# A change to a kernel

A Trainium2 kernel in Tile. Each change is traced through the code before it is run; then its result is given, and at the end why.

## The inputs

From the reference program:

~~~python
D_MODEL = 1024
BATCH = 1
SEQ = 1024
DEPTH = 1
NSA_HEADS = 8
NSA_KV_HEADS = 2
HEAD_DIM = 64
CMP_BLOCK = 32
CMP_STRIDE = 16
CMP_HIDDEN = 256
SEL_BLOCK = 64
N_SEL = 16
WINDOW = 512
Q_BLOCK = 64
FORCE_BONUS = 1e3
NEG_INF = -1e30
ROPE_THETA = 500000.0
ROPE_DIM = HEAD_DIM // 4
SSM_WIDTH = D_MODEL // 2
SSM_GROUP = 16
SSM_GROUPS = SSM_WIDTH // SSM_GROUP
SSM_STATE = 64
D_FF = 4 * D_MODEL
EPS = 1e-6
NSA_WIDTH = NSA_HEADS * HEAD_DIM
KV_WIDTH = NSA_KV_HEADS * HEAD_DIM
SPLITS = (NSA_WIDTH, 6 * KV_WIDTH, 3 * NSA_HEADS, SSM_WIDTH, 2 * D_MODEL)
IN_WIDTH = sum(SPLITS)
kernel_name = "hybrid_nsa_s5_gated_block"
~~~

The reference program's inputs, by name, type and shape:

~~~text
x: float32 [1, 1024, 1024]
norm_mix_g: float32 [1, 1024]
w_in: float32 [1, 1024, 3864]
cmp_pe: float32 [1, 32, 64]
cmp_k_w1: float32 [1, 2048, 256]
cmp_k_w2: float32 [1, 256, 64]
cmp_v_w1: float32 [1, 2048, 256]
cmp_v_w2: float32 [1, 256, 64]
ssm_lam_re: float32 [1, 32, 64]
ssm_lam_im: float32 [1, 32, 64]
ssm_log_step: float32 [1, 32]
ssm_b_re: float32 [1, 32, 64, 16]
ssm_b_im: float32 [1, 32, 64, 16]
ssm_c_re: float32 [1, 32, 16, 64]
ssm_c_im: float32 [1, 32, 16, 64]
ssm_d: float32 [1, 512]
w_attn_branch: float32 [1, 512, 1024]
w_ssm_val: float32 [1, 512, 1024]
w_ssm_gate: float32 [1, 512, 1024]
w_out: float32 [1, 1024, 1024]
norm_mlp_g: float32 [1, 1024]
w_up: float32 [1, 1024, 4096]
w_down: float32 [1, 4096, 1024]
norm_final_g: float32 [1024]
~~~

## The kernel

This version passes the check below.

~~~python
import math
from contextlib import ExitStack
import numpy as np
import concourse.bass as bass
import concourse.tile as tile
from concourse import mybir
from concourse.masks import make_identity
from concourse._compat import with_exitstack
F32 = mybir.dt.float32
F32R = mybir.dt.float32r
AF = mybir.ActivationFunctionType
ALU = mybir.AluOpType
AX = mybir.AxisListType
PSUM = bass.MemoryType.PSUM
DRAM = bass.MemoryType.DRAM
P = 128
S = 1024
D = 1024
NB = 8
KD = 8
NG = 32
QW = 524
NEG = -1e30
EPS = 1e-6
GELU_C = math.sqrt(2.0 / math.pi)
INV2PI = 1.0 / (2.0 * math.pi)
MAGIC = 12582912.0
PI2 = (6.28125, 1.9350051879882812e-3, 3.0199159819567529e-7)
PI_LO = 3.1415925
def f32(ap):
    return ap.bitcast(F32)
@with_exitstack
def hybrid_block(ctx: ExitStack, tc: tile.TileContext, a: dict, out: bass.AP, dbg=None):
    nc = tc.nc
    V, A, G, T = nc.vector, nc.scalar, nc.gpsimd, nc.tensor
    cpool = ctx.enter_context(tc.tile_pool(name="cpool", bufs=1))
    dram = ctx.enter_context(tc.tile_pool(name="scratch", bufs=1, space=DRAM))
    oppool = ctx.enter_context(tc.tile_pool(name="oppool", bufs=8))
    ident = cpool.tile([P, P], F32, name="ident")
    make_identity(nc, ident)
    identr = cpool.tile([P, P], F32R, name="identr")
    V.tensor_copy(identr, ident)
    g_mix = cpool.tile([P, KD], F32, name="g_mix")
    g_mlp = cpool.tile([P, KD], F32, name="g_mlp")
    neghalf = cpool.tile([P, 1], F32, name="neghalf")
    G.memset(neghalf, -0.5)
    def dtile(shape, name):
        return dram.tile(list(shape), F32, name=name)
    u_d = [dtile([P, 8, P], f"u_d{i}") for i in range(4)]
    y_d = [dtile([8, P, P], f"y_d{i}") for i in range(4)]
    kv_d = [dtile([P, 2, 512], f"kv_d{i}") for i in range(2)]
    qkv_d = [[dtile([P, QW], f"qkv_d{g}_{b}") for b in range(NB)] for g in range(2)]
    at_d = [dtile([P, S], f"at_d{i}") for i in range(4)]
    mg_d = [dtile([P, S], f"mg_d{i}") for i in range(16)]
    sb_d = [dtile([P, S], f"sb_d{i}") for i in range(8)]
    def operand(name):
        return oppool.tile([P, 2, S], F32R, name=name, tag="opT")
    def weights(pool, src, n, hi=None, lo=None):
        raw = pool.tile([P, n], F32, name="raw", tag="raw", bufs=nbuf[0])
        nc.sync.dma_start(raw, src)
        w = pool.tile([P, 2, n], F32R, name="w", tag="w", bufs=nbuf[1])
        (hi or A.copy)(w[:, 0, :], raw)
        (lo or V.tensor_tensor)(w[:, 1, :], raw, f32(w[:, 0, :]), op=ALU.subtract)
        return w
    def mm3(ps, pairs, first=True, last=True):
        n = len(pairs)
        for i, (wh, wl, xh, xl) in enumerate(pairs):
            T.matmul(ps, lhsT=wh, rhs=xh, start=first and i == 0, stop=False)
            T.matmul(ps, lhsT=wl, rhs=xh, start=False, stop=False)
            T.matmul(ps, lhsT=wh, rhs=xl, start=False, stop=last and i == n - 1)
    def rms_rows(pool, xb, jtag, jb):
        junk = pool.tile([P, D], F32, name="junk", tag=jtag, bufs=jb)
        ss = pool.tile([P, 2], F32, name="ss", tag="ss")
        A.activation(junk, xb, AF.Square, accum_out=ss[:, 0:1])
        V.tensor_scalar(ss[:, 1:2], ss[:, 0:1], 1.0 / D, EPS, op0=ALU.mult, op1=ALU.add)
        rstd = pool.tile([P, 1], F32, name="rstd", tag="rstd")
        G.tensor_tensor(rstd, ss[:, 1:2], neghalf, op=ALU.pow)
        return rstd
    def transpose_norm(pool, ppool, xs4, gain, dst, half):
        for k in range(KD):
            pt = ppool.tile([P, 512], F32, name="pt", tag="d")
            for j in range(4):
                T.transpose(pt[:, j * P:(j + 1) * P], xs4[j][:, k * P:(k + 1) * P], ident)
            sl = slice(half * 512, half * 512 + 512)
            A.activation(dst[k][:, 0, sl], pt, AF.Copy, scale=gain[:, k:k + 1])
            V.scalar_tensor_tensor(dst[k][:, 1, sl], pt, gain[:, k:k + 1], f32(dst[k][:, 0, sl]),
                                   op0=ALU.mult, op1=ALU.subtract)
    kvc = cpool.tile([P, 2, 2, 64], F32R, name="kvc")
    vcc = cpool.tile([64, 2, 2, 64], F32R, name="vcc")
    wp_ctx = ExitStack()
    wpool = wp_ctx.enter_context(tc.tile_pool(name="wpool", bufs=1))
    nbuf = [2, 4]
    hT = [operand(f"hT{k}") for k in range(KD)]
    with ExitStack() as st1:
        dps = st1.enter_context(tc.tile_pool(name="dps", bufs=3, space=PSUM))
        sps = st1.enter_context(tc.tile_pool(name="sps", bufs=5, space=PSUM))
        sp = st1.enter_context(tc.tile_pool(name="sp", bufs=1))
        tp = st1.enter_context(tc.tile_pool(name="tp", bufs=2))
        nc.sync.dma_start(g_mix, a["g_mix"])
        nc.sync.dma_start(g_mlp, a["g_mlp"])
        for half in range(2):
            xs4 = []
            for j in range(4):
                xb = tp.tile([P, D], F32, name="xb", tag="pb", bufs=10)
                nc.sync.dma_start(xb, a["x"][(half * 4 + j) * P:(half * 4 + j + 1) * P, :])
                rstd = rms_rows(tp, xb, "t4", 2)
                xs = tp.tile([P, D], F32, name="xs", tag="pb", bufs=10)
                V.tensor_scalar(xs, xb, rstd, None, op0=ALU.mult)
                xs4.append(xs)
            transpose_norm(tp, dps, xs4, g_mix, hT, half)
        def sc(name, n=NG):
            return sp.tile([P, n], F32, name=name)
        lre, lim, lst = sc("lre"), sc("lim"), sc("lst")
        nc.scalar.dma_start(lre, a["lam_re"])
        nc.scalar.dma_start(lim, a["lam_im"])
        nc.scalar.dma_start(lst, a["log_step"])
        bX, bY = (tp.tile([P, 512], F32, name=n, tag="pb", bufs=10) for n in ("bX", "bY"))
        cR, cI = (sc(n, 512) for n in ("cR", "cI"))
        nc.scalar.dma_start(bX, a["b_ri"])
        nc.scalar.dma_start(bY, a["b_ir"])
        nc.scalar.dma_start(cR, a["c_re"])
        nc.scalar.dma_start(cI, a["c_im"])
        dT = sp.tile([16, NG], F32, name="dT")
        nc.scalar.dma_start(dT, a["d_skip"])
        cidx = sp.tile([P, P], F32, name="cidx")
        G.iota(cidx, pattern=[[1, P]], base=0, channel_multiplier=0, allow_small_or_imprecise_dtypes=True)
        def tt(o, x, y, op):
            V.tensor_tensor(o, x, y, op=op)
        def reduce_angle(y, x, n):
            V.tensor_scalar(n, x, INV2PI, MAGIC, op0=ALU.mult, op1=ALU.add)
            V.tensor_scalar(n, n, -MAGIC, None, op0=ALU.add)
            V.scalar_tensor_tensor(y, n, -PI2[0], x, op0=ALU.mult, op1=ALU.add)
            V.scalar_tensor_tensor(y, n, -PI2[1], y, op0=ALU.mult, op1=ALU.add)
            V.scalar_tensor_tensor(y, n, -PI2[2], y, op0=ALU.mult, op1=ALU.add)
            V.tensor_scalar(y, y, PI_LO, -PI_LO, op0=ALU.min, op1=ALU.max)
        step, la, th, nn, sn, cs1, tmp, tmp2 = (sc(n) for n in ("step", "la", "th", "nn", "sn", "cs1", "tmp", "tmp2"))
        A.activation(step, lst, AF.Exp)
        tt(la, lre, step, ALU.mult)
        tt(th, lim, step, ALU.mult)
        reduce_angle(th, th, nn)
        A.activation(sn, th, AF.Sin)
        A.activation(tmp, th, AF.Sin, scale=0.5)
        tt(tmp, tmp, tmp, ALU.mult)
        V.tensor_scalar(cs1, tmp, -2.0, None, op0=ALU.mult)
        em = sc("em")
        V.tensor_scalar(tmp, la, 1.0 / 64.0, None, op0=ALU.mult)
        V.tensor_scalar(em, tmp, 1.0 / 720.0, 1.0 / 120.0, op0=ALU.mult, op1=ALU.add)
        for cf in (1.0 / 24.0, 1.0 / 6.0, 0.5, 1.0):
            tt(em, em, tmp, ALU.mult)
            V.tensor_scalar(em, em, cf, None, op0=ALU.add)
        tt(em, em, tmp, ALU.mult)
        for _ in range(6):
            V.scalar_tensor_tensor(em, em, 2.0, em, op0=ALU.add, op1=ALU.mult)
        er, rr, phi = sc("er"), sc("rr"), sc("phi")
        V.tensor_scalar(er, em, 1.0, None, op0=ALU.add)
        tt(rr, er, er, ALU.mult)
        tt(rr, rr, rr, ALU.mult)
        tt(rr, rr, rr, ALU.mult)
        V.tensor_scalar(phi, th, 8.0, None, op0=ALU.mult)
        reduce_angle(phi, phi, nn)
        pr = sp.tile([P, 9, NG], F32, name="pr")
        pi = sp.tile([P, 9, NG], F32, name="pi")
        G.memset(pr[:, 0, :], 1.0)
        G.memset(pi[:, 0, :], 0.0)
        qre, qim = sc("qre"), sc("qim")
        V.scalar_tensor_tensor(qre, cs1, 1.0, em, op0=ALU.add, op1=ALU.mult)
        tt(qre, qre, cs1, ALU.add)
        tt(qim, er, sn, ALU.mult)
        V.tensor_scalar(pr[:, 1, :], qre, 1.0, None, op0=ALU.add)
        V.tensor_copy(pi[:, 1, :], qim)
        for t in range(2, 9):
            tt(tmp, pr[:, t - 1, :], pr[:, 1, :], ALU.mult)
            tt(tmp2, pi[:, t - 1, :], pi[:, 1, :], ALU.mult)
            tt(pr[:, t, :], tmp, tmp2, ALU.subtract)
            tt(tmp, pr[:, t - 1, :], pi[:, 1, :], ALU.mult)
            tt(tmp2, pi[:, t - 1, :], pr[:, 1, :], ALU.mult)
            tt(pi[:, t, :], tmp, tmp2, ALU.add)
        den, fre, fim, frs, fis = (sc(n) for n in ("den", "fre", "fim", "frs", "fis"))
        tt(den, lre, lre, ALU.mult)
        tt(tmp, lim, lim, ALU.mult)
        tt(den, den, tmp, ALU.add)
        V.reciprocal(den, den)
        tt(fre, qre, lre, ALU.mult)
        tt(tmp, qim, lim, ALU.mult)
        tt(fre, fre, tmp, ALU.add)
        tt(fre, fre, den, ALU.mult)
        tt(fim, qim, lre, ALU.mult)
        tt(tmp, qre, lim, ALU.mult)
        tt(fim, fim, tmp, ALU.subtract)
        tt(fim, fim, den, ALU.mult)
        lo, hi = slice(0, 64), slice(64, 128)
        V.tensor_scalar(frs[lo], fre[lo], -1.0, None, op0=ALU.mult)
        V.tensor_copy(frs[hi], fre[hi])
        V.tensor_scalar(fis[lo], fim[lo], -1.0, None, op0=ALU.mult)
        V.tensor_copy(fis[hi], fim[hi])
        B1 = sp.tile([P, NG, 16], F32, name="B1")
        B2 = sp.tile([P, NG, 16], F32, name="B2")
        bt_ = tp.tile([P, NG, 16], F32, name="bt_", tag="t4")
        def bc(x):
            return x.unsqueeze(2).to_broadcast([P, NG, 16])
        bX3 = bX.rearrange("p (g c) -> p g c", c=16)
        bY3 = bY.rearrange("p (g c) -> p g c", c=16)
        tt(B1, bX3, bc(fre), ALU.mult)
        tt(bt_, bY3, bc(fis), ALU.mult)
        tt(B1, B1, bt_, ALU.add)
        tt(B2, bY3, bc(frs), ALU.mult)
        tt(bt_, bX3, bc(fim), ALU.mult)
        tt(B2, B2, bt_, ALU.subtract)
        a1 = sp.tile([P, 9, NG], F32, name="a1")
        a2 = sp.tile([P, 9, NG], F32, name="a2")
        V.tensor_copy(a1[lo], pr[lo])
        V.tensor_scalar(a1[hi], pi[hi], -1.0, None, op0=ALU.mult)
        V.tensor_scalar(a2[lo], pi[lo], -1.0, None, op0=ALU.mult)
        V.tensor_scalar(a2[hi], pr[hi], -1.0, None, op0=ALU.mult)
        rvr = sp.tile([P, 8, NG], F32, name="rvr")
        rvi = sp.tile([P, 8, NG], F32, name="rvi")
        for t in range(8):
            G.tensor_copy(rvr[:, 7 - t, :], pr[:, t, :])
            G.tensor_copy(rvi[:, 7 - t, :], pi[:, t, :])
        cR3 = cR.rearrange("p (g c) -> p g c", c=16)
        cI3 = cI.rearrange("p (g c) -> p g c", c=16)
        ddiag = sp.tile([16, NG, 16], F32, name="ddiag")
        V.tensor_tensor(ddiag, dT.unsqueeze(2).to_broadcast([16, NG, 16]),
                        ident[0:16, 0:16].unsqueeze(1).to_broadcast([16, NG, 16]), op=ALU.mult)
        def u_unit(i):
            w = weights(wpool, a["w_u"][i], S)
            ust = tp.tile([P, 8, P], F32, name="ust", tag="ust", bufs=1)
            for h in range(2):
                ps = dps.tile([P, 512], F32, name="ps_u", tag="d")
                mm3(ps, [(w[:, 0, k * P:(k + 1) * P], w[:, 1, k * P:(k + 1) * P],
                          hT[k][:, 0, h * 512:h * 512 + 512], hT[k][:, 1, h * 512:h * 512 + 512]) for k in range(KD)])
                A.copy(ust[:, :, h * 64:h * 64 + 64], ps.rearrange("p (c s) -> p s c", s=8))
            nc.sync.dma_start(u_d[i], ust)
        def kv_unit(i):
            w = weights(wpool, a["w_kvc"][i], S)
            kst = tp.tile([P, 2, 512], F32, name="kst", tag="ust", bufs=1)
            for h in range(2):
                ps = dps.tile([P, 512], F32, name="ps_k", tag="d")
                mm3(ps, [(w[:, 0, k * P:(k + 1) * P], w[:, 1, k * P:(k + 1) * P],
                          hT[k][:, 0, h * 512:h * 512 + 512], hT[k][:, 1, h * 512:h * 512 + 512]) for k in range(KD)])
                A.copy(kst[:, :, h * 256:h * 256 + 256], ps.rearrange("p (m r) -> p r m", r=2))
            nc.sync.dma_start(kv_d[i], kst)
        def qkv_group(g):
            ws = [weights(wpool, a["w_qkv"][g, j], 2 * QW) for j in range(4)]
            for b in range(NB):
                stg = tp.tile([P, QW], F32, name="stg", tag="stg")
                ps0 = dps.tile([P, 262], F32, name="ps_a", tag="d")
                ps1 = dps.tile([P, 262], F32, name="ps_b", tag="d")
                for k in range(KD):
                    w = ws[k // 2]
                    o = (k % 2) * QW
                    xh, xl = hT[k][:, 0, b * P:(b + 1) * P], hT[k][:, 1, b * P:(b + 1) * P]
                    f, l = k == 0, k == KD - 1
                    for c, ps in ((0, ps0), (262, ps1)):
                        wh, wl = w[:, 0, o + c:o + c + 262], w[:, 1, o + c:o + c + 262]
                        T.matmul(ps, lhsT=xh, rhs=wh, start=f, stop=False)
                        T.matmul(ps, lhsT=xh, rhs=wl, start=False, stop=False)
                        T.matmul(ps, lhsT=xl, rhs=wh, start=False, stop=l)
                A.copy(stg[:, 0:262], ps0)
                A.copy(stg[:, 262:524], ps1)
                nc.sync.dma_start(qkv_d[g][b], stg)
        def s5_prep(bt):
            gs = slice(bt * 8, bt * 8 + 8)
            x = tp.tile([P, 8, P], F32, name="ang", tag="t4")
            V.tensor_tensor(x, phi[:, gs].unsqueeze(2).to_broadcast([P, 8, P]),
                            cidx.unsqueeze(1).to_broadcast([P, 8, P]), op=ALU.mult)
            n = tp.tile([P, 8, P], F32, name="angn", tag="t4")
            reduce_angle(x, x, n)
            sinT = tp.tile([P, 8, P], F32, name="sinT", tag="pb", bufs=10)
            cosT = tp.tile([P, 8, P], F32, name="cosT", tag="pb", bufs=10)
            A.activation(sinT, x, AF.Sin)
            A.activation(n, x, AF.Sin, scale=0.5)
            V.tensor_tensor(n, n, n, op=ALU.mult)
            V.tensor_scalar(cosT, n, -2.0, 1.0, op0=ALU.mult, op1=ALU.add)
            def c4(c3):
                return c3[:, gs, :].unsqueeze(2).to_broadcast([P, 8, 9, 16])
            def p4(t3, n=9):
                return t3[:, :, gs].rearrange("p t g -> p g t").unsqueeze(3).to_broadcast([P, 8, n, 16])
            vv = tp.tile([P, 8, 9, 16], F32, name="vv", tag="vv", bufs=1)
            vt = tp.tile([P, 8, 9, 16], F32, name="vt", tag="t4")
            V.tensor_tensor(vv, c4(cR3), p4(a1), op=ALU.mult)
            V.tensor_tensor(vt, c4(cI3), p4(a2), op=ALU.mult)
            V.tensor_tensor(vv, vv, vt, op=ALU.add)
            vw = tp.tile([P, 8, 8, 16], F32, name="vw", tag="pb", bufs=10)
            A.copy(vw[0:64], vv[64:128, :, 1:9, :])
            A.activation(vw[64:128], vv[0:64, :, 1:9, :], AF.Copy, scale=-1.0)
            def r4(t3):
                return t3[:, :, gs].rearrange("p t g -> p g t").unsqueeze(2).to_broadcast([P, 8, 16, 8])
            wq = tp.tile([P, 8, 16, 8], F32, name="wq", tag="t4")
            wq2 = tp.tile([P, 8, 16, 8], F32, name="wq2", tag="t4")
            V.tensor_tensor(wq, B1[:, gs, :].unsqueeze(3).to_broadcast([P, 8, 16, 8]), r4(rvr), op=ALU.mult)
            V.tensor_tensor(wq2, B2[:, gs, :].unsqueeze(3).to_broadcast([P, 8, 16, 8]), r4(rvi), op=ALU.mult)
            V.tensor_tensor(wq, wq, wq2, op=ALU.add)
            w1 = tp.tile([P, 8, P], F32, name="w1s", tag="pb", bufs=10)
            w2 = tp.tile([P, 8, P], F32, name="w2s", tag="pb", bufs=10)
            for h in range(2):
                pw = sps.tile([P, 4, P], F32, name="pw", tag="s")
                for j in range(4):
                    T.transpose(pw[:, j, :], wq[:, h * 4 + j, :, :].rearrange("p c s -> p (c s)"), ident)
                hs = slice(h * 4, h * 4 + 4)
                A.copy(w1[:, hs, :], pw)
                A.copy(w2[:, hs, 0:64], pw[:, :, 64:128])
                A.activation(w2[:, hs, 64:128], pw[:, :, 0:64], AF.Copy, scale=-1.0)
            krow = tp.tile([16, 8, 8, 16], F32, name="krow", tag="pb", bufs=10)
            for h in range(2):
                pk = sps.tile([16, 4, P], F32, name="pk", tag="s")
                for j in range(4):
                    g = h * 4 + j
                    T.matmul(pk[:, j, :], lhsT=B1[:, bt * 8 + g, :],
                             rhs=vv[:, g, 0:8, :].rearrange("p t c -> p (t c)"), start=True, stop=True)
                A.copy(krow[:, h * 4:h * 4 + 4, :, :], pk.rearrange("p g (t c) -> p g t c", c=16))
            V.tensor_tensor(krow[:, :, 0, :], krow[:, :, 0, :], ddiag[:, gs, :], op=ALU.add)
            tz = tp.tile([P, 8, 8, 16], F32, name="tz", tag="pb", bufs=10)
            G.memset(tz, 0.0)
            tzv = tz.rearrange("(i s) g t c -> i s g t c", s=8)
            for s in range(8):
                nc.gpsimd.dma_start(tzv[:, s, :, s:8, :], krow[:, :, 0:8 - s, :])
            return sinT, cosT, vv, vw, w1, w2, tz
        def s5_main(bt, tabs):
            sinT, cosT, vv, vw, w1, w2, tz = tabs
            U = tp.tile([P, 8, P], F32, name="U", tag="pb", bufs=10)
            nc.sync.dma_start(U, u_d[bt].rearrange("(g i) s c -> (i s) g c", i=16))
            cG = tp.tile([P, 8, P + 1], F32, name="cG", tag="pb", bufs=10)
            sG = tp.tile([P, 8, P + 1], F32, name="sG", tag="pb", bufs=10)
            G.memset(cG[:, :, 0:1], 0.0)
            G.memset(sG[:, :, 0:1], 0.0)
            for h in range(2):
                hs = slice(h * 4, h * 4 + 4)
                p1 = sps.tile([P, 4, P], F32, name="p1", tag="s")
                p2 = sps.tile([P, 4, P], F32, name="p2", tag="s")
                for j in range(4):
                    g = h * 4 + j
                    T.matmul(p1[:, j, :], lhsT=w1[:, g, :], rhs=U[:, g, :], start=True, stop=True)
                    T.matmul(p2[:, j, :], lhsT=w2[:, g, :], rhs=U[:, g, :], start=True, stop=True)
                x1 = tp.tile([P, 4, P], F32, name="x1", tag="t2", bufs=3)
                x2 = tp.tile([P, 4, P], F32, name="x2", tag="t2", bufs=3)
                V.tensor_tensor(x1, p1, cosT[:, hs, :], op=ALU.mult)
                V.tensor_tensor(x2, p2, sinT[:, hs, :], op=ALU.mult)
                V.tensor_tensor(x1, x1, x2, op=ALU.add)
                gg = tp.tile([P, 4, P], F32, name="gg", tag="t2", bufs=3)
                for j in range(4):
                    g = bt * 8 + h * 4 + j
                    V.tensor_tensor_scan(gg[:, j, :], rr[:, g:g + 1].to_broadcast([P, P]), x1[:, j, :], 0.0,
                                         op0=ALU.mult, op1=ALU.add)
                V.tensor_tensor(cG[:, hs, 1:P + 1], gg, cosT[:, hs, :], op=ALU.mult)
                V.tensor_tensor(sG[:, hs, 1:P + 1], gg, sinT[:, hs, :], op=ALU.mult)
                py = sps.tile([P, 4, P], F32, name="py", tag="s")
                for j in range(4):
                    g = h * 4 + j
                    T.matmul(py[:, j, :], lhsT=tz[:, g, :, :].rearrange("p t c -> p (t c)"), rhs=U[:, g, :],
                             start=True, stop=False)
                    T.matmul(py[:, j, :], lhsT=vv[:, g, 1:9, :].rearrange("p t c -> p (t c)"), rhs=cG[:, g, 0:P],
                             start=False, stop=False)
                    T.matmul(py[:, j, :], lhsT=vw[:, g, :, :].rearrange("p t c -> p (t c)"), rhs=sG[:, g, 0:P],
                             start=False, stop=True)
                ysb = gelu(tp, py, [P, 4, P], "t2", 3)
                nc.sync.dma_start(y_d[bt][hs].rearrange("g p c -> p g c"), ysb)
        def gelu(pool, ps, shape, tag, bufs):
            y = pool.tile(shape, F32, name="gy", tag=tag, bufs=bufs)
            z = pool.tile(shape, F32, name="gz", tag=tag, bufs=bufs)
            A.copy(y, ps)
            V.tensor_tensor(z, y, y, op=ALU.mult)
            V.tensor_scalar(z, z, 0.044715, 1.0, op0=ALU.mult, op1=ALU.add)
            V.tensor_tensor(z, z, y, op=ALU.mult)
            A.activation(z, z, AF.Tanh, scale=GELU_C)
            V.scalar_tensor_tensor(z, z, 1.0, y, op0=ALU.add, op1=ALU.mult)
            V.tensor_scalar(z, z, 0.5, None, op0=ALU.mult)
            return z
        def compress(i):
            kc2 = tp.tile([P, 2, 512], F32, name="kc2", tag="t4")
            for r in range(2):
                nc.sync.dma_start(kc2[r * 64:(r + 1) * 64], kv_d[i][:, r, :].rearrange("(g d) m -> d g m", g=2))
            xj = tp.tile([P, 16, 2, 64], F32, name="xj", tag="xj", bufs=1)
            G.memset(xj[:, :, :, 63:64], 0.0)
            for g in range(2):
                for jh in range(2):
                    src = kc2[:, g, jh * 8:jh * 8 + 504].rearrange("p (n j) -> p j n", j=8)
                    V.tensor_tensor(xj[:, jh * 8:jh * 8 + 8, g, 0:63], src,
                                    pe2[:, jh * 8:jh * 8 + 8].unsqueeze(2).to_broadcast([P, 8, 63]), op=ALU.add)
            ph = sps.tile([P, 256], F32, name="ph", tag="s")
            for q in range(4):
                w1r = wpool.tile([P, S], F32, name="raw", tag="raw", bufs=nbuf[0])
                nc.sync.dma_start(w1r, a["w_c1"][i, q])
                for jj in range(4):
                    j = q * 4 + jj
                    T.matmul(ph, lhsT=xj[:, j, :, :].rearrange("p g n -> p (g n)"), rhs=w1r[:, jj * 256:jj * 256 + 256],
                             start=j == 0, stop=j == 15)
            hg = gelu(tp, ph, [P, 256], "t2", 3)
            pt = sps.tile([P, 2, P], F32, name="pth", tag="s")
            for c in range(2):
                T.transpose(pt[:, c, :], hg[:, c * P:(c + 1) * P], ident)
            hgT = tp.tile([P, 2, P], F32, name="hgT", tag="t2", bufs=3)
            V.tensor_copy(hgT, pt)
            for g in range(2):
                po = sps.tile([64, 64], F32, name="po", tag="s")
                for c in range(2):
                    T.matmul(po, lhsT=hgT[:, c, g * 64:g * 64 + 64], rhs=wc2[:, i, c, :], start=c == 0, stop=c == 1)
                if i == 1:
                    V.tensor_copy(vcc[:, g, 0, :], po)
                    V.tensor_tensor(vcc[:, g, 1, :], po, f32(vcc[:, g, 0, :]), op=ALU.subtract)
                else:
                    kk = tp.tile([64, 2, 2, 64], F32R, name="kkc", tag="kkc")
                    for dup in range(2):
                        V.tensor_copy(kk[:, 0, dup, :], po)
                    for dup in range(2):
                        V.tensor_tensor(kk[:, 1, dup, :], po, f32(kk[:, 0, dup, :]), op=ALU.subtract)
                    pk = sps.tile([P, 2, 64], F32R, name="pkc", tag="s")
                    for c in range(2):
                        T.transpose(pk[:, c, :], kk[:, c, :, :].rearrange("p e d -> p (e d)"), identr[0:64, 0:64])
                    V.tensor_copy(kvc[:, g, :, :], f32(pk))
        pe2 = sp.tile([P, 16], F32, name="pe2")
        nc.scalar.dma_start(pe2, a["pe2"])
        wc2 = sp.tile([P, 2, 2, 64], F32, name="wc2")
        nc.scalar.dma_start(wc2, a["w_c2"])
        for i in range(4):
            u_unit(i)
        tabs = s5_prep(0)
        for i in range(2):
            kv_unit(i)
        s5_main(0, tabs)
        tabs = s5_prep(1)
        for i in range(2):
            compress(i)
        qkv_group(0)
        s5_main(1, tabs)
        tabs = s5_prep(2)
        s5_main(2, tabs)
        tabs = s5_prep(3)
        qkv_group(1)
        s5_main(3, tabs)
    with ExitStack() as st2:
        ssp = st2.enter_context(tc.tile_pool(name="ssp", bufs=2, space=PSUM))
        tps = st2.enter_context(tc.tile_pool(name="tps", bufs=1, space=PSUM))
        ops = st2.enter_context(tc.tile_pool(name="ops", bufs=1, space=PSUM))
        dps = st2.enter_context(tc.tile_pool(name="dps2", bufs=2, space=PSUM))
        kp = st2.enter_context(tc.tile_pool(name="kp", bufs=6))
        ap_ = st2.enter_context(tc.tile_pool(name="ap_", bufs=1))
        mp = st2.enter_context(tc.tile_pool(name="mp", bufs=1))
        rope = mp.tile([P, NB, 2, 16], F32, name="rope")
        nc.scalar.dma_start(rope, a["rope"])
        cmask = mp.tile([P, S], F32, name="cmask")
        G.memset(cmask, 0.0)
        G.affine_select(out=cmask[:, S - P:S], in_=cmask[:, S - P:S], compare_op=ALU.is_ge, fill=NEG, base=0,
                        pattern=[[-1, P]], channel_multiplier=1)
        wmask = mp.tile([P, 5 * P], F32, name="wmask")
        G.memset(wmask, 0.0)
        G.affine_select(out=wmask[:, 4 * P:], in_=wmask[:, 4 * P:], compare_op=ALU.is_ge, fill=NEG, base=0,
                        pattern=[[-1, P]], channel_multiplier=1)
        G.affine_select(out=wmask[:, 0:P], in_=wmask[:, 0:P], compare_op=ALU.is_ge, fill=NEG, base=-1,
                        pattern=[[1, P]], channel_multiplier=-1)
        kmask = mp.tile([P, NB, 64], F32, name="kmask")
        G.memset(kmask, 0.0)
        G.affine_select(out=kmask, in_=kmask, compare_op=ALU.is_ge, fill=NEG, base=-31,
                        pattern=[[P, NB], [-16, 64]], channel_multiplier=1)
        anym = mp.tile([P, 1], F32, name="anym")
        G.memset(anym, 1.0)
        G.affine_select(out=anym, in_=anym, compare_op=ALU.is_ge, fill=0.0, base=-31,
                        pattern=[[0, 1]], channel_multiplier=1)
        kT = {}
        vT = {}
        def prep(g, b):
            raw = ap_.tile([P, QW], F32, name="qraw", tag="qraw", bufs=1)
            nc.scalar.dma_start(raw, qkv_d[g][b])
            q3 = raw[:, 0:256].rearrange("p (h d) -> p h d", d=64)
            r3 = raw[:, 0:384].rearrange("p (h d) -> p h d", d=64)
            qs = ap_.tile([P, 2, 4, 2, 64], F32R, name="qs", tag="qs", bufs=1)
            A.copy(qs[:, 0, :, 0, :], q3)
            V.tensor_tensor(qs[:, 0, :, 1, :], q3, f32(qs[:, 0, :, 0, :]), op=ALU.subtract)
            vt = kp.tile([P, 2, 2, 64], F32R, name="vt", tag="vt", bufs=10)
            v3 = raw[:, 384:512].rearrange("p (j d) -> p j d", d=64)
            A.copy(vt[:, :, 0, :], v3)
            V.tensor_tensor(vt[:, :, 1, :], v3, f32(vt[:, :, 0, :]), op=ALU.subtract)
            vT[g, b] = vt
            gt = ap_.tile([P, 4, 3], F32, name="gt", tag="gt", bufs=2)
            A.activation(gt, raw[:, 512:524].rearrange("p (h j) -> p h j", j=3), AF.Tanh, scale=0.5)
            V.tensor_scalar(gt, gt, 0.5, 0.5, op0=ALU.mult, op1=ALU.add)
            if b == 0:
                V.tensor_scalar(gt[:, :, 0], gt[:, :, 0], anym, None, op0=ALU.mult)
            tC = ap_.tile([P, 6, 16], F32, name="tC", tag="tC", bufs=1)
            tS = ap_.tile([P, 6, 16], F32, name="tS", tag="tS", bufs=1)
            V.tensor_tensor(tC, r3[:, :, 0:16], rope[:, b, 0, :].unsqueeze(1).to_broadcast([P, 6, 16]), op=ALU.mult)
            V.tensor_tensor(tS, r3[:, :, 0:16], rope[:, b, 1, :].unsqueeze(1).to_broadcast([P, 6, 16]), op=ALU.mult)
            V.tensor_tensor(r3[:, :, 0:8], tC[:, :, 0:8], tS[:, :, 8:16], op=ALU.subtract)
            V.tensor_tensor(r3[:, :, 8:16], tC[:, :, 8:16], tS[:, :, 0:8], op=ALU.add)
            A.copy(qs[:, 1, :, 0, :], q3)
            V.tensor_tensor(qs[:, 1, :, 1, :], q3, f32(qs[:, 1, :, 0, :]), op=ALU.subtract)
            kk = ap_.tile([P, 2, 2, 2, 64], F32R, name="kk", tag="kk", bufs=1)
            k3 = raw[:, 256:384].rearrange("p (j d) -> p j d", d=64)
            k4 = k3.unsqueeze(2).to_broadcast([P, 2, 2, 64])
            A.copy(kk[:, :, 0, :, :], k4)
            V.tensor_tensor(kk[:, :, 1, :, :], k4, f32(kk[:, :, 0, :, :]), op=ALU.subtract)
            qT = ap_.tile([P, 2, 4, P], F32R, name="qT", tag="qT", bufs=2)
            for r in range(2):
                pq = tps.tile([P, 4, P], F32R, name="pq", tag="t")
                for h in range(4):
                    T.transpose(pq[:, h, :], qs[:, r, h, :, :].rearrange("p e d -> p (e d)"), identr)
                A.copy(qT[:, r, :, :], f32(pq))
            pk = tps.tile([P, 4, P], F32R, name="pk", tag="t")
            for j in range(4):
                T.transpose(pk[:, j, :], kk[:, j // 2, j % 2, :, :].rearrange("p e d -> p (e d)"), identr)
            hf, o = b // 4, (b % 4) * P
            for j in range(2):
                if b % 4 == 0:
                    kT[g, j, hf] = kp.tile([P, 2, 512], F32R, name="kT", tag="kT", bufs=6)
                V.tensor_copy(kT[g, j, hf][:, :, o:o + P], f32(pk[:, 2 * j:2 * j + 2, :]))
            return qT, gt
        def pv(o_ps, pt_ps, vlist, first, last, rows=P):
            n = len(vlist)
            hi_ = ap_.tile([P, 2, 2, P], F32R, name="ph_", tag="ph_", bufs=2)
            lo_ = ap_.tile([P, 2, 2, P], F32R, name="pl_", tag="pl_", bufs=2)
            A.copy(hi_[0:rows, 0:n], pt_ps[0:rows, 0:n])
            V.tensor_tensor(lo_[0:rows, 0:n], pt_ps[0:rows, 0:n], f32(hi_[0:rows, 0:n]), op=ALU.subtract)
            for i, v in enumerate(vlist):
                T.matmul(o_ps, lhsT=v, rhs=hi_[0:rows, i], start=first and i == 0, stop=False)
                T.matmul(o_ps, lhsT=v, rhs=lo_[0:rows, i], start=False, stop=last and i == n - 1)
        def attention(g, b, qT, gt):
            pc_ps = tps.tile([P, 4, 64], F32, name="pc_ps", tag="t")
            for h in range(4):
                for e in range(2):
                    T.matmul(pc_ps[:, h, :], lhsT=qT[:, 0, h, :], rhs=kvc[:, g, e, :], start=e == 0, stop=e == 1)
            pc = ap_.tile([P, 4, 64], F32, name="pc", tag="pc", bufs=2)
            V.tensor_tensor(pc, pc_ps, kmask[:, b, :].unsqueeze(1).to_broadcast([P, 4, 64]), op=ALU.add)
            st = ap_.tile([P, 3, 4], F32, name="st", tag="st", bufs=2)
            V.tensor_reduce(st[:, 0, :], pc, axis=AX.X, op=ALU.max)
            V.tensor_tensor(pc, pc, st[:, 0, :].unsqueeze(2).to_broadcast([P, 4, 64]), op=ALU.subtract)
            A.activation(pc, pc, AF.Exp, scale=0.125)
            V.tensor_reduce(st[:, 1, :], pc, axis=AX.X, op=ALU.add)
            V.reciprocal(st[:, 2, :], st[:, 1, :])
            V.tensor_tensor(st[:, 2, :], st[:, 2, :], gt[:, :, 0], op=ALU.mult)
            V.tensor_tensor(pc, pc, st[:, 2, :].unsqueeze(2).to_broadcast([P, 4, 64]), op=ALU.mult)
            for hp in range(2):
                o_ps = ops.tile([P, 2, P], F32, name="o_ps", tag="o")
                pt = tps.tile([64, 1, 2, P], F32, name="ptc", tag="t")
                for j in range(2):
                    T.transpose(pt[:, 0, j, :], pc[:, hp * 2 + j, :], ident)
                pv(o_ps, pt, [vcc[:, g, :, :].rearrange("p e d -> p (e d)")], True, False, rows=64)
                for br in range(2):
                    k0 = max(0, b - 4) if br else 0
                    nk = b - k0 + 1
                    w = nk * P
                    st2_ = ap_.tile([P, 4, 2], F32, name="st2_", tag="st2_", bufs=4)
                    pp = []
                    for j in range(2):
                        h = hp * 2 + j
                        s_ps = ssp.tile([P, S], F32, name="s_ps", tag="s")
                        c = 0
                        while c < w:
                            kpos = k0 * P + c
                            hf, o = kpos // 512, kpos % 512
                            n = min(512 - o, w - c, 512 - c % 512)
                            for e in range(2):
                                T.matmul(s_ps[:, c:c + n], lhsT=qT[:, 1, h, :], rhs=kT[g, br, hf][:, e, o:o + n],
                                         start=e == 0, stop=e == 1)
                            c += n
                        msk = wmask if (br and b >= 4) else cmask[:, S - w:S]
                        V.tensor_tensor_reduce(s_ps[:, 0:w], s_ps[:, 0:w], msk, 1.0, NEG * 2, op0=ALU.add, op1=ALU.max,
                                               accum_out=st2_[:, 0, j:j + 1])
                        V.tensor_scalar(st2_[:, 1, j:j + 1], st2_[:, 0, j:j + 1], -0.125, None, op0=ALU.mult)
                        p = ap_.tile([P, S], F32, name="p", tag="p", bufs=4)
                        A.activation(p[:, 0:w], s_ps[:, 0:w], AF.Exp, scale=0.125, bias=st2_[:, 1, j:j + 1],
                                     accum_out=st2_[:, 2, j:j + 1])
                        V.reciprocal(st2_[:, 3, j:j + 1], st2_[:, 2, j:j + 1])
                        V.tensor_tensor(st2_[:, 3, j:j + 1], st2_[:, 3, j:j + 1], gt[:, h, 1 + br:2 + br], op=ALU.mult)
                        V.tensor_scalar(p[:, 0:w], p[:, 0:w], st2_[:, 3, j:j + 1], None, op0=ALU.mult)
                        pp.append(p)
                    for i0 in range(0, nk, 2):
                        n = min(2, nk - i0)
                        pt = tps.tile([P, 2, 2, P], F32, name="pt", tag="t")
                        for i in range(n):
                            for j in range(2):
                                T.transpose(pt[:, i, j, :], pp[j][:, (i0 + i) * P:(i0 + i + 1) * P], ident)
                        pv(o_ps, pt, [vT[g, k0 + i0 + i][:, br, :, :].rearrange("p e d -> p (e d)") for i in range(n)],
                           False, br == 1 and i0 + n == nk)
                ot = ap_.tile([64, 2, P], F32, name="ot", tag="ot", bufs=2)
                A.copy(ot, o_ps[64:128])
                os_ = ap_.tile([P, P], F32, name="os_", tag="os_", bufs=2)
                for j in range(2):
                    V.tensor_tensor(os_[j * 64:j * 64 + 64, :], o_ps[0:64, j, :], ot[:, j, :], op=ALU.add)
                nc.sync.dma_start(at_d[g * 2 + hp][:, b * P:(b + 1) * P], os_)
        def merge_unit(f):
            w = weights(wpool, a["w_mg"][f], S)
            st = ap_.tile([P, S], F32, name="mst", tag="mst", bufs=2)
            for h in range(2):
                ps = dps.tile([P, 512], F32, name="ps_m", tag="d")
                mm3(ps, [(w[:, 0, k * P:(k + 1) * P], w[:, 1, k * P:(k + 1) * P],
                          hT[k][:, 0, h * 512:h * 512 + 512], hT[k][:, 1, h * 512:h * 512 + 512]) for k in range(KD)])
                A.activation(st[:, h * 512:h * 512 + 512], ps, AF.Tanh, scale=0.5)
            nc.sync.dma_start(mg_d[f], st)
        def load_operand(src, name):
            raw = wpool.tile([P, S], F32, name="raw", tag="raw", bufs=nbuf[0])
            src(raw)
            o = operand(name)
            return raw, o
        def y_operand(bt):
            raw = wpool.tile([P, S], F32, name="raw", tag="raw", bufs=nbuf[0])
            rv = raw.rearrange("p (t c) -> p t c", t=8)
            for g in range(8):
                nc.sync.dma_start(rv[g * 16:(g + 1) * 16], y_d[bt][g].rearrange("(t i) c -> i t c", i=16))
            o = operand(f"yT{bt}")
            o4 = o.rearrange("p e (c t) -> p e t c", t=8)
            A.copy(o4[:, 0], rv)
            V.tensor_tensor(o4[:, 1], rv, f32(o4[:, 0]), op=ALU.subtract)
            return o
        def valgate(fp, yT):
            wv = weights(wpool, a["w_val"][fp], S)
            wg = weights(wpool, a["w_gate"][fp], S)
            for i in range(2):
                f = fp * 2 + i
                tb = ap_.tile([P, S], F32, name="tb", tag="mst", bufs=2)
                nc.scalar.dma_start(tb, mg_d[8 + f])
                for h in range(2):
                    hs = slice(h * 512, h * 512 + 512)
                    pss = []
                    for w in (wv, wg):
                        ps = dps.tile([P, 512], F32, name="ps_v", tag="d")
                        mm3(ps, [(w[:, 0, k * 256 + i * P:k * 256 + (i + 1) * P],
                                  w[:, 1, k * 256 + i * P:k * 256 + (i + 1) * P],
                                  yT[k][:, 0, hs], yT[k][:, 1, hs]) for k in range(4)])
                        pss.append(ps)
                    tg = ap_.tile([P, 512], F32, name="tg", tag="tg", bufs=1)
                    A.activation(tg, pss[1], AF.Tanh, scale=0.5)
                    V.scalar_tensor_tensor(tg, tg, 1.0, pss[0], op0=ALU.add, op1=ALU.mult)
                    V.scalar_tensor_tensor(tb[:, hs], tb[:, hs], 1.0, tg, op0=ALU.add, op1=ALU.mult)
                nc.sync.dma_start(sb_d[f], tb)
        seq = [(g, b) for g in range(2) for b in range(NB)]
        nxt = prep(*seq[0])
        for i, (g, b) in enumerate(seq):
            cur = nxt
            if i + 1 < len(seq):
                nxt = prep(*seq[i + 1])
            attention(g, b, *cur)
        for f in range(16):
            merge_unit(f)
        yT = [y_operand(i) for i in range(4)]
        for fp in range(4):
            valgate(fp, yT)
    wp_ctx.close()
    with ExitStack() as st3:
        dps = st3.enter_context(tc.tile_pool(name="dps3", bufs=8, space=PSUM))
        wpool = st3.enter_context(tc.tile_pool(name="wpool3", bufs=1))
        nbuf[:] = [3, 5]
        xp = st3.enter_context(tc.tile_pool(name="xp", bufs=1))
        with ExitStack() as st3a:
            ep = st3a.enter_context(tc.tile_pool(name="ep", bufs=1))
            aT = []
            for i in range(4):
                raw = wpool.tile([P, S], F32, name="raw", tag="raw", bufs=nbuf[0])
                nc.sync.dma_start(raw, at_d[i])
                o = operand(f"aT{i}")
                A.copy(o[:, 0], raw)
                V.tensor_tensor(o[:, 1], raw, f32(o[:, 0]), op=ALU.subtract)
                aT.append(o)
            mT = []
            for fp in range(4):
                w = weights(wpool, a["w_ab"][fp], S)
                for i in range(2):
                    f = fp * 2 + i
                    ta = ep.tile([P, S], F32, name="ta", tag="e4", bufs=5)
                    nc.scalar.dma_start(ta, mg_d[f])
                    sb = ep.tile([P, S], F32, name="sb", tag="e4", bufs=5)
                    nc.scalar.dma_start(sb, sb_d[f])
                    m = operand(f"mT{f}") if f < 4 else ep.tile([P, 2, S], F32R, name=f"mT{f}")
                    for h in range(2):
                        hs = slice(h * 512, h * 512 + 512)
                        ps = dps.tile([P, 512], F32, name="ps_ab", tag="d")
                        mm3(ps, [(w[:, 0, k * 256 + i * P:k * 256 + (i + 1) * P],
                                  w[:, 1, k * 256 + i * P:k * 256 + (i + 1) * P],
                                  aT[k][:, 0, hs], aT[k][:, 1, hs]) for k in range(4)])
                        V.scalar_tensor_tensor(ta[:, hs], ta[:, hs], 1.0, ps, op0=ALU.add, op1=ALU.mult)
                        V.scalar_tensor_tensor(ta[:, hs], sb[:, hs], 0.5, ta[:, hs], op0=ALU.mult, op1=ALU.add)
                        A.activation(m[:, 0, hs], ta[:, hs], AF.Copy, scale=0.5)
                        V.scalar_tensor_tensor(m[:, 1, hs], ta[:, hs], 0.5, f32(m[:, 0, hs]),
                                               op0=ALU.mult, op1=ALU.subtract)
                    mT.append(m)
            xr = []
            for b in range(NB):
                t = xp.tile([P, D], F32, name=f"xr{b}")
                nc.scalar.dma_start(t, a["x"][b * P:(b + 1) * P, :])
                xr.append(t)
            for c in range(2):
                ws = [weights(wpool, a["w_out"][c, j], S) for j in range(4)]
                for b in range(NB):
                    bs = slice(b * P, b * P + P)
                    ps = dps.tile([P, 512], F32, name="ps_o", tag="d")
                    mm3(ps, [(mT[k][:, 0, bs], mT[k][:, 1, bs],
                              ws[k // 2][:, 0, (k % 2) * 512:(k % 2) * 512 + 512],
                              ws[k // 2][:, 1, (k % 2) * 512:(k % 2) * 512 + 512]) for k in range(KD)])
                    V.tensor_tensor(xr[b][:, c * 512:c * 512 + 512], xr[b][:, c * 512:c * 512 + 512], ps, op=ALU.add)
            h2 = None
            h2T = None
            for half in range(2):
                xs4 = []
                for j in range(4):
                    b = half * 4 + j
                    rstd = rms_rows(ep, xr[b], "e4", 5)
                    xs = ep.tile([P, D], F32, name="xs", tag="e4", bufs=5)
                    V.tensor_scalar(xs, xr[b], rstd, None, op0=ALU.mult)
                    xs4.append(xs)
                if h2T is None:
                    h2T = [operand(f"h2T{k}") for k in range(KD)]
                transpose_norm(ep, dps, xs4, g_mlp, h2T, half)
        fpool = st3.enter_context(tc.tile_pool(name="fpool", bufs=1))
        gfin = fpool.tile([P, D], F32, name="gfin")
        nc.scalar.dma_start(gfin, a["g_fin"])
        def up(i):
            w = weights(wpool, a["w_up"][i], S)
            act = fpool.tile([P, 2, S], F32R, name="act", tag="act", bufs=4)
            for h in range(2):
                hs = slice(h * 512, h * 512 + 512)
                ps = dps.tile([P, 512], F32, name="ps_up", tag="d")
                mm3(ps, [(w[:, 0, k * P:(k + 1) * P], w[:, 1, k * P:(k + 1) * P],
                          h2T[k][:, 0, hs], h2T[k][:, 1, hs]) for k in range(KD)])
                r = fpool.tile([P, 512], F32, name="r", tag="r", bufs=2)
                A.activation(r, ps, AF.Relu)
                V.tensor_tensor(r, r, r, op=ALU.mult)
                A.copy(act[:, 0, hs], r)
                V.tensor_tensor(act[:, 1, hs], r, f32(act[:, 0, hs]), op=ALU.subtract)
            return act
        def down(i, acts, last):
            ws = [weights(wpool, a["w_down"][2 * i + j], S) for j in range(2)]
            for b in range(NB):
                bs = slice(b * P, b * P + P)
                for c in range(2):
                    cs = slice(c * 512, c * 512 + 512)
                    ps = dps.tile([P, 512], F32, name="ps_dn", tag="d")
                    mm3(ps, [(acts[j][:, 0, bs], acts[j][:, 1, bs], ws[j][:, 0, cs], ws[j][:, 1, cs]) for j in range(2)])
                    V.tensor_tensor(xr[b][:, cs], xr[b][:, cs], ps, op=ALU.add)
                if last:
                    rstd = rms_rows(fpool, xr[b], "junk", 1)
                    V.scalar_tensor_tensor(xr[b], xr[b], rstd, gfin, op0=ALU.mult, op1=ALU.mult)
                    nc.sync.dma_start(out[b * P:(b + 1) * P, :], xr[b])
        prev = None
        for i in range(16):
            cur = [up(2 * i), up(2 * i + 1)]
            if prev is not None:
                down(i - 1, prev, False)
            prev = cur
        down(15, prev, True)
def host_layout(inp):
    f = {k: np.asarray(v) for k, v in inp.items()}
    c = np.ascontiguousarray
    r = {"x": c(f["x"][0])}
    r["g_mix"] = c(f["norm_mix_g"][0].reshape(8, P).T)
    r["g_mlp"] = c(f["norm_mlp_g"][0].reshape(8, P).T)
    r["g_fin"] = c(np.broadcast_to(f["norm_final_g"][None, :], (P, D)))
    w = f["w_in"][0]
    kv0, gt0, u0, m0 = 512, 1280, 1304, 1816
    def ktile(m, n):
        kk, cc = m.shape
        return c(m.reshape(kk // P, P, cc // n, n).transpose(2, 1, 0, 3).reshape(cc // n, P, kk // P * n))
    wq = []
    for g in range(2):
        cols = [w[:, g * 256:g * 256 + 256]]
        for j in (2, 4, 3, 5):
            cols.append(w[:, kv0 + j * 128 + g * 64:kv0 + j * 128 + g * 64 + 64])
        cols.append(w[:, gt0 + g * 12:gt0 + g * 12 + 12])
        m = np.concatenate(cols, axis=1)
        wq.append(m.reshape(4, 2, P, QW).transpose(0, 2, 1, 3).reshape(4, P, 2 * QW))
    r["w_qkv"] = c(np.stack(wq))
    r["w_kvc"] = ktile(w[:, kv0:kv0 + 256], P)
    r["w_u"] = ktile(w[:, u0:u0 + 512], P)
    r["w_mg"] = ktile(w[:, m0:m0 + 2048], P)
    r["w_val"] = ktile(f["w_ssm_val"][0], 256)
    r["w_gate"] = ktile(f["w_ssm_gate"][0], 256)
    r["w_ab"] = ktile(f["w_attn_branch"][0], 256)
    r["w_out"] = c(f["w_out"][0].reshape(4, 2, P, 2, 512).transpose(3, 0, 2, 1, 4).reshape(2, 4, P, S))
    r["w_up"] = ktile(f["w_up"][0], P)
    r["w_down"] = c(f["w_down"][0].reshape(32, P, D))
    w1 = np.stack([f["cmp_k_w1"][0], f["cmp_v_w1"][0]])
    r["w_c1"] = c(w1.reshape(2, 4, 4, P, 256).transpose(0, 1, 3, 2, 4).reshape(2, 4, P, S))
    w2 = np.stack([f["cmp_k_w2"][0], f["cmp_v_w2"][0]])
    r["w_c2"] = c(w2.reshape(2, 2, P, 64).transpose(2, 0, 1, 3))
    r["pe2"] = c(f["cmp_pe"][0].reshape(16, 2, 64).transpose(1, 2, 0).reshape(P, 16))
    def dup(x, y):
        return c(np.concatenate([x, y], axis=0))
    for n, k in (("lam_re", "ssm_lam_re"), ("lam_im", "ssm_lam_im")):
        r[n] = dup(f[k][0].T, f[k][0].T)
    r["log_step"] = c(np.broadcast_to(f["ssm_log_step"][0][None, :], (P, NG)))
    br = f["ssm_b_re"][0].transpose(1, 0, 2).reshape(64, 512)
    bi = f["ssm_b_im"][0].transpose(1, 0, 2).reshape(64, 512)
    r["b_ri"], r["b_ir"] = dup(br, bi), dup(bi, br)
    cr = f["ssm_c_re"][0].transpose(2, 0, 1).reshape(64, 512)
    ci = f["ssm_c_im"][0].transpose(2, 0, 1).reshape(64, 512)
    r["c_re"], r["c_im"] = dup(cr, cr), dup(ci, ci)
    r["d_skip"] = c(f["ssm_d"][0].reshape(NG, 16).T)
    inv = np.float32(500000.0) ** (-(np.arange(8, dtype=np.float32) * np.float32(2.0)) / np.float32(16.0))
    ang = np.arange(S, dtype=np.float32)[:, None] * inv[None, :].astype(np.float32)
    cs = np.stack([np.tile(np.cos(ang), (1, 2)), np.tile(np.sin(ang), (1, 2))], axis=1).astype(np.float32)
    r["rope"] = c(cs.reshape(NB, P, 2, 16).transpose(1, 0, 2, 3))
    return r
def kernel(**inputs):
    import concourse.bacc as bacc
    from concourse.bass_utils import run_bass_kernel_spmd
    arrays = host_layout(inputs)
    nc = bacc.Bacc("TRN2", target_bir_lowering=False, num_devices=1)
    aps = {}
    for name, arr in arrays.items():
        aps[name] = nc.dram_tensor(name, arr.shape, mybir.dt.from_np(arr.dtype), kind="ExternalInput").ap()
    out = nc.dram_tensor("out_0_dram", (S, D), F32, kind="ExternalOutput").ap()
    with tile.TileContext(nc) as tc:
        hybrid_block(tc, aps, out)
    res = run_bass_kernel_spmd(nc, [arrays], core_ids=[0])
    return res.results[0]["out_0_dram"].reshape(1, S, D)
~~~

## The check

Each version is built for the chip and then run in the instruction-level simulator with its race detector on. The run must end, and the outputs must be finite and agree with the reference within bounds. A version can fail by a data race, a semaphore race, a deadlock, NaN or inf, wrong values, a read of memory that it has not written, or a refusal by the build. The simulator fills memory that was never written with NaN and refuses most reads of bytes that still belong to an earlier tile. Tile gives a tile its slot at its first write; tiles of one tag take their slots in the order in which the code first writes them, while other ready work may be reordered; a deadlock over slots is found when the kernel is built. The race detector takes semaphore waits and drains, with what follows from them, as order. Queue order serves between TensorE's matmuls and transposes, except in the row-tile case below; on another engine it does not order a compute instruction's write after an earlier compute instruction's read, whatever the distance. It also counts as data races, when nothing orders them, two engines on one PSUM bank and 32-partition quadrant, reads included; two matmuls from different row tiles of one tiling mode into one bank and quadrant; and two Pool instructions in which different Q7 cores both read or both write the same 16 partitions, the cores being counted from each operand's start partition. A wait on an engine's compute instruction covers its earlier compute instructions. Most reads of SBUF or PSUM bytes last written under another tensor's name are refused, padding included.

## Change 1, to the kernel above

~~~diff
--- before.py
+++ after.py
@@ -430,9 +430,9 @@
         s5_main(3, tabs)
     with ExitStack() as st2:
         ssp = st2.enter_context(tc.tile_pool(name="ssp", bufs=2, space=PSUM))
-        tps = st2.enter_context(tc.tile_pool(name="tps", bufs=1, space=PSUM))
+        tps = st2.enter_context(tc.tile_pool(name="tps", bufs=2, space=PSUM))
         ops = st2.enter_context(tc.tile_pool(name="ops", bufs=1, space=PSUM))
-        dps = st2.enter_context(tc.tile_pool(name="dps2", bufs=2, space=PSUM))
+        dps = st2.enter_context(tc.tile_pool(name="dps2", bufs=1, space=PSUM))
         kp = st2.enter_context(tc.tile_pool(name="kp", bufs=6))
         ap_ = st2.enter_context(tc.tile_pool(name="ap_", bufs=1))
         mp = st2.enter_context(tc.tile_pool(name="mp", bufs=1))
@@ -610,16 +610,16 @@
                 nc.scalar.dma_start(tb, mg_d[8 + f])
                 for h in range(2):
                     hs = slice(h * 512, h * 512 + 512)
-                    pss = []
-                    for w in (wv, wg):
+                    tg = ap_.tile([P, 512], F32, name="tg", tag="tg", bufs=1)
+                    for w in (wg, wv):
                         ps = dps.tile([P, 512], F32, name="ps_v", tag="d")
                         mm3(ps, [(w[:, 0, k * 256 + i * P:k * 256 + (i + 1) * P],
                                   w[:, 1, k * 256 + i * P:k * 256 + (i + 1) * P],
                                   yT[k][:, 0, hs], yT[k][:, 1, hs]) for k in range(4)])
-                        pss.append(ps)
-                    tg = ap_.tile([P, 512], F32, name="tg", tag="tg", bufs=1)
-                    A.activation(tg, pss[1], AF.Tanh, scale=0.5)
-                    V.scalar_tensor_tensor(tg, tg, 1.0, pss[0], op0=ALU.add, op1=ALU.mult)
+                        if w is wg:
+                            A.activation(tg, ps, AF.Tanh, scale=0.5)
+                        else:
+                            V.scalar_tensor_tensor(tg, tg, 1.0, ps, op0=ALU.add, op1=ALU.mult)
                     V.scalar_tensor_tensor(tb[:, hs], tb[:, hs], 1.0, tg, op0=ALU.add, op1=ALU.mult)
                 nc.sync.dma_start(sb_d[f], tb)
         seq = [(g, b) for g in range(2) for b in range(NB)]
~~~

### Trace

1. The diff, in order.
 - Hunk 1a: `tps` goes from `bufs=1` to `bufs=2`. Its only tag is "t", carrying `pq`, `pk`, `pc_ps`, `ptc` and `pt`.
 - Hunk 1b: `dps2` goes from `bufs=2` to `bufs=1`. Its only tag is "d", carrying `ps_m` and `ps_v`.
 - Hunk 2: in `valgate`, `tg` is created before the inner loop, the list `pss` goes, the loop order becomes `(wg, wv)`, and each `ps` is consumed right after its `mm3`. Tags touched: "d" in PSUM and "tg" in SBUF.

2. PSUM space in the second stage. `s_ps` is [128, 1024] F32, 4096 bytes, two banks, with two buffers: 4 banks. The largest "t" tile is `pq`, `pk` or `pt`, 4·128·4 = 2048 bytes, one bank; two buffers: 2 banks. `o_ps` is 1024 bytes, padded to one bank. "d" is 512·4 = 2048 bytes, one buffer: 1 bank. The sum is 4+2+1+1 = 8 banks, exactly the 8 of 2 KiB per partition that the Trainium skill's PSUM page gives. Before it was 4+1+1+2 = 8. The space closes. The first-stage pools (3+5) and `dps3` (8) belong to `ExitStack` blocks that are not open at the same time.

3. Does the second "t" slot let a tile see stale data? First trip, `prep(0,0)`: `pq` for r=0 takes a slot, r=1 the other, and `pk` reuses a slot once `A.copy(qT[:, 0, :, :], f32(pq))` has read it. Each `pq` gets four transposes, h=0..3, covering all 512 columns before the whole-tile read. `pk` gets j=0..3 and is read in the two slices `2*j:2*j+2`. All is written under its own name.

4. Partly written "t" tiles. `pt` is [P, 2, 2, P]; at b=0, nk=1, so n=1 and only `pt[:, 0, :, :]` is written. `pv` reads `pt_ps[0:rows, 0:n]`, that is index 0 alone. A middle trip, b=3, nk=4: i0=0 and 2, n=2, full. Last trip, b=7: br=0 has nk=8, four full tiles; br=1 has k0=3, nk=5, so the third has n=1 and again reads only index 0. `ptc` is [64, 1, 2, P], both j written, read on rows 0:64. Nothing reads the unwritten half, whichever slot it falls in.

5. Can two "t" tiles now collide in a bank, or two groups disturb each other's written-bits? Each slot is a whole bank, so the copy by ScalarE out of one slot and transposes into the other touch different banks. Inside `pc_ps`, each h runs e=0 with `start=True` and then e=1 before the next h begins. A start for h+1 clears the bank's bits but not the data of h, which is already complete, as the PSUM page says. The four transposes of `pt` accumulate nothing. Closed.

6. Does more run-ahead break `o_ps`? The group opens with `pv(..., True, False, rows=64)` and ends at `br == 1 and i0 + n == nk`. All those matmuls write the same region of one tile. The tracked write-after-write dependencies keep them in code order even when transposes into the other slot move forward. `hi_` and `lo_` each have two buffers, and a third use waits for the matmuls that read the first. The K=64 matmuls come first and the K=128 ones later, neither touched by the diff: they are not two row tiles of one tiling mode.

7. Could a larger "t" pool deadlock with the other tags? `prep(i+1)` is written ahead of `attention(i)`. At (1,4), `pk` holds a "t" slot while two new `kT` tiles need slots. The six in use are four for g=0 and two for g=1 with hf=0. The g=0 ones are freed by `attention(0,7)`, whose "t" tiles come earlier in code order. For `vt`, the eleventh at (1,2) needs `vT[0,0]`, last read in `attention(0,7)`, also earlier. No wait points forward.

8. `merge_unit` with one "d" slot. f=0, h=0: 24 matmuls fill `ps_m`, then Tanh reads it into `st`; h=1 takes the slot after that read. The same holds at f=7 and f=15. `st` needs a "mst" slot, freed by an earlier `nc.sync.dma_start(mg_d[f], st)` that depends only on earlier tiles. Only one `ps_m` is live at a time, so one slot suffices.

9. `valgate` with one "d" slot: is there a point where two `ps_v` must be alive? fp=0, i=0, h=0: the first `ps` takes 12 matmuls with `wg`; `A.activation(tg, ps, AF.Tanh, scale=0.5)` is its sole reader. The second takes the slot after that and runs 12 matmuls with `wv`. `V.scalar_tensor_tensor(tg, tg, 1.0, ps, ...)` is its sole reader. No later line names the first `ps`, so removing the list leaves at most one live. Then h=1 starts `wg` after the Vector read. The last trip, fp=3, i=1, h=1, has the same shape.

10. `tg` has one buffer and is now created earlier. Its first write is still the Tanh. For h=1 that write waits for the h=0 `V.scalar_tensor_tensor(tb[:, hs], ...)`, which needs only `tb` and the finished `tg`. That chain does not need the "d" slot held by the new gate `ps`: the h=0 value product has already read its own `ps`. No cycle. Moving the `tile()` call takes no slot earlier, since a slot is given at first write.

11. Values and selection. The old code took `pss[1]`, from `wg`, into Tanh and `pss[0]`, from `wv`, as the multiplier. `w is wg` is true on the first trip and false on the second, as `weights` returned two distinct tiles. The arithmetic is (tanh(0.5·gate)+1)·val, identical. The "w" loads keep their code order `wv`, `wg`, two of four slots each fp. The Vector op has one PSUM input and one SBUF input, legal, and ScalarE may read PSUM.

12. Bank conflict on the single "d" bank: ScalarE reads, TensorE writes, VectorE reads, TensorE writes again, all in the same bank and quadrants. Read after write is a tracked dependency within the tile. The next tile's first matmul (`start=True`) waits for the release that depends on every accessor of the previous one. Each cross-engine pair has a wait.

13. Forecast: a pass is expected. The riskiest new access is the `wv` matmul group entering the bank that Tanh has just read. It is closed by that Tanh being the only reader of the gate `ps`, placed before the next `dps.tile`, with the slot release covering it. The PSUM total fits exactly at 8 banks, and the gate and value roles are kept.

Verdict before the run: it passes the check (chance of passing: 95 in 100).

### Result

The version passed the check.

## Why change 1 passed

A near version deadlocked:

~~~text
DeadlockException: Deadlock detected!
Tile tb_8603 (needed by I-8604, InstDMACopy from kernel.py::610) is waiting for a slot of tag 'mst' of pool 'ap_' (bufs=2); all of that tag's slots are held by tb_8467, tb_8530.
Tile ps_v_8482 (needed by I-8483, InstMatmult from kernel.py::68) is waiting for a slot of tag 'd' of pool 'dps2' (bufs=1); all of that tag's slots are held by ps_v_8469.
Tile w_8731 (needed by I-8732, InstTensorCopy from kernel.py::62) is waiting for a slot of tag 'w' (without tag= or offset=, a tile's tag is its name) of pool 'wpool' (bufs=4); all of that tag's slots are held by w_8459, w_8464, w_8595, w_8600.
[cut]
~~~

From that version to this one:

~~~diff
--- before.py
+++ after.py
@@ -611,14 +611,14 @@
                 for h in range(2):
                     hs = slice(h * 512, h * 512 + 512)
-                    pss = []
-                    for w in (wv, wg):
+                    tg = ap_.tile([P, 512], F32, name="tg", tag="tg", bufs=1)
+                    for w in (wg, wv):
                         ps = dps.tile([P, 512], F32, name="ps_v", tag="d")
                         mm3(ps, [(w[:, 0, k * 256 + i * P:k * 256 + (i + 1) * P],
                                   w[:, 1, k * 256 + i * P:k * 256 + (i + 1) * P],
                                   yT[k][:, 0, hs], yT[k][:, 1, hs]) for k in range(4)])
-                        pss.append(ps)
-                    tg = ap_.tile([P, 512], F32, name="tg", tag="tg", bufs=1)
-                    A.activation(tg, pss[1], AF.Tanh, scale=0.5)
-                    V.scalar_tensor_tensor(tg, tg, 1.0, pss[0], op0=ALU.add, op1=ALU.mult)
+                        if w is wg:
+                            A.activation(tg, ps, AF.Tanh, scale=0.5)
+                        else:
+                            V.scalar_tensor_tensor(tg, tg, 1.0, ps, op0=ALU.add, op1=ALU.mult)
                     V.scalar_tensor_tensor(tb[:, hs], tb[:, hs], 1.0, tg, op0=ALU.add, op1=ALU.mult)
                 nc.sync.dma_start(sb_d[f], tb)
~~~

The riskiest place is `valgate`, since tag "d" of `dps2` now has one slot. The passing code gives each `ps_v` one reader and places it before the next tile of the tag is written. With `wg` first, `A.activation(tg, ps, AF.Tanh, scale=0.5)` empties the gate tile. The `wv` matmuls then refill the slot, and `V.scalar_tensor_tensor(tg, tg, 1.0, ps, ...)` empties it again. Nothing reads the gate tile later, because its result sits in `tg`.

The near version kept both tiles in `pss`. `ps_v_8469` held the only slot until the Vector op that reads `pss[0]`. That op needs `tg`, which the Tanh writes from `pss[1]`, and `pss[1]` is `ps_v_8482`, waiting for the slot. The message prints that wait and that holder. The release chain is read from the code. The waits of `tb_8603` and `w_8731` are likely backlog behind it: their slots are held by tiles of `valgate` calls that cannot finish.

The deciding rule comes from the check's text and the message: a tile takes its slot at its first write, and a tag with one slot cannot hold two tiles that one result still needs. The larger "t" pool fits: 4 + 2 + 1 + 1 = 8 banks, the total on the Trainium skill's PSUM page.

The trace in hindsight. The forecast was right. Step 9 decided it by asking whether two `ps_v` must live at once and finding one reader for each before the next fill. Step 10 closed the single `tg` slot, and step 12 the hand-over of the one bank between engines. The recounts agree: 8 banks, 24 matmuls per `ps_m`, 12 per `ps_v`, six `kT` tiles in use at (1,4), and the eleventh `vt` at (1,2). The pass settles the doubts of steps 6 and 7 about run-ahead and slot waits in the build and simulator; a chip is not run. No step rested on a left-out line.

To carry over. When a PSUM tag is cut to one slot, check for each tile that its last reader does not depend on a later tile of that tag; here, consuming the gate product before the value product starts is what made one slot enough.
